# A change to a kernel

A Trainium2 kernel in Tile. Each change is traced through the code before it is run; then its result is given, and at the end why.

## The inputs

From the reference program:

~~~python
D_MODEL = 2048
BATCH = 1
SEQ = 512
DEPTH = 2
CHUNK = 64
QBLOCK = 128
ATT_WIDTH = D_MODEL // 2
DIFF_HEAD_DIM = 64
DIFF_V_DIM = 2 * DIFF_HEAD_DIM
DIFF_HEADS = ATT_WIDTH // DIFF_V_DIM
SSM_WIDTH = D_MODEL // 2
SSM_HEAD_DIM = 64
SSM_HEADS = SSM_WIDTH // SSM_HEAD_DIM
SSM_GROUPS = 2
SSM_STATE = 128
CONV_WIDTH = 4
XBC_WIDTH = SSM_WIDTH + 2 * SSM_GROUPS * SSM_STATE
EVEN_IN = 4 * ATT_WIDTH + SSM_WIDTH + XBC_WIDTH + SSM_HEADS
POOL_WINDOWS = (2, 4, 8, 16)
POOL_WIDTH = D_MODEL
POOL_NGROUPS = len(POOL_WINDOWS)
POOL_GROUP = POOL_WIDTH // POOL_NGROUPS
N_EVEN = (DEPTH + 1) // 2
N_ODD = DEPTH // 2
DEEPNORM_ALPHA = (2.0 * DEPTH) ** 0.25
DEEPNORM_BETA = (8.0 * DEPTH) ** -0.25
LN_EPS = 1e-5
RMS_EPS = 1e-5
kernel_name = "hybrid_diffattn_ssd_pool_deepnorm"
F32 = jnp.float32
_drawn_inputs = setup_inputs
def setup_inputs(seed: int = 0) -> dict:
    key = jax.random.key(seed)
    ks = jax.random.split(key, 24)
    nrm = jax.random.normal
    dt0 = jnp.exp(jax.random.uniform(ks[4], (N_EVEN, SSM_HEADS), F32) * (math.log(0.1) - math.log(0.001))
                  + math.log(0.001))
    mix_w = ATT_WIDTH + SSM_WIDTH
    return {
        "x": nrm(ks[0], (BATCH, SEQ, D_MODEL), F32),
        "ev_w_in": nrm(ks[1], (N_EVEN, D_MODEL, EVEN_IN), F32) * D_MODEL ** -0.5,
        "ev_conv_w": nrm(ks[2], (N_EVEN, CONV_WIDTH, XBC_WIDTH), F32) * CONV_WIDTH ** -0.5,
        "ev_conv_b": 0.01 * nrm(ks[3], (N_EVEN, XBC_WIDTH), F32),
        "ev_dt_bias": dt0 + jnp.log(-jnp.expm1(-dt0)),
        "ev_a_log": jnp.log(jax.random.uniform(ks[5], (N_EVEN, SSM_HEADS), F32, 1.0, 16.0)),
        "ev_d_skip": 1.0 + 0.1 * nrm(ks[6], (N_EVEN, SSM_HEADS), F32),
        "ev_ssm_norm_g": 1.0 + 0.02 * nrm(ks[7], (N_EVEN, SSM_WIDTH), F32),
        "ev_lambda_q1": 0.1 * nrm(ks[8], (N_EVEN, DIFF_HEAD_DIM), F32),
        "ev_lambda_k1": 0.1 * nrm(ks[9], (N_EVEN, DIFF_HEAD_DIM), F32),
        "ev_lambda_q2": 0.1 * nrm(ks[10], (N_EVEN, DIFF_HEAD_DIM), F32),
        "ev_lambda_k2": 0.1 * nrm(ks[11], (N_EVEN, DIFF_HEAD_DIM), F32),
        "ev_subln_g": 1.0 + 0.02 * nrm(ks[12], (N_EVEN, DIFF_V_DIM), F32),
        "ev_w_out": nrm(ks[13], (N_EVEN, mix_w, D_MODEL), F32) * mix_w ** -0.5 * DEEPNORM_BETA,
        "od_w_in": nrm(ks[14], (N_ODD, D_MODEL, 2 * POOL_WIDTH), F32) * D_MODEL ** -0.5,
        "od_w_grp": nrm(ks[15], (N_ODD, POOL_NGROUPS, POOL_GROUP, POOL_GROUP), F32) * POOL_GROUP ** -0.5,
        "od_b_grp": 0.01 * nrm(ks[16], (N_ODD, POOL_NGROUPS, POOL_GROUP), F32),
        "od_scale": 1.0 + 0.02 * nrm(ks[17], (N_ODD, POOL_WIDTH), F32),
        "od_w_out": nrm(ks[18], (N_ODD, POOL_WIDTH, D_MODEL), F32) * POOL_WIDTH ** -0.5 * DEEPNORM_BETA,
        "ln_g": 1.0 + 0.02 * nrm(ks[19], (DEPTH, D_MODEL), F32),
        "ln_b": 0.02 * nrm(ks[20], (DEPTH, D_MODEL), F32),
    }
def setup_inputs(seed=0):
    import zlib
    import numpy as np
    out = dict(_drawn_inputs(seed))
    spreads = {}
    factors = {'ev_conv_b': 8.0,
     'ev_d_skip': 3.557,
     'ev_ssm_norm_g': 8.0,
     'ev_lambda_q1': 4.714,
     'ev_lambda_k1': 8.0,
     'ev_lambda_q2': 8.0,
     'ev_lambda_k2': 2.69,
     'ev_subln_g': 8.0,
     'od_b_grp': 8.0,
     'od_scale': 8.0}
    for name, (base, spread) in spreads.items():
        noise = np.random.default_rng([zlib.crc32(name.encode()), seed]).standard_normal(out[name].shape)
        drawn = base * np.exp(spread * noise) if base else spread * noise
        out[name] = __import__('jax').numpy.asarray(drawn.astype(out[name].dtype))
    for name, factor in factors.items():
        out[name] = (out[name] * factor).astype(out[name].dtype)
    return out
~~~

## The kernel

This version passes the check below.

~~~python
import math
from contextlib import ExitStack
import concourse.bass as bass
import concourse.tile as tile
from concourse import mybir
from concourse._compat import with_exitstack
F32 = mybir.dt.float32
F32R = mybir.dt.float32r
AF = mybir.ActivationFunctionType
ALU = mybir.AluOpType
AX = mybir.AxisListType
PSUM = bass.MemoryType.PSUM
DRAM = bass.MemoryType.DRAM
P = 128
T = 512
D = 2048
NT = T // P
KT = D // P
HEADS = 8
DEPTH = 2
ALPHA = (2.0 * DEPTH) ** 0.25
LAM_INIT = 0.8 - 0.6 * math.exp(-0.3 * 0)
EPS = 1e-5
GROUPS = (346, 346, 348, 512, 512)
WINDOWS = (2, 4, 8, 16)
NEG = -3.0e38
HP = 1000
C_CONVW = 0
C_CONVB = C_CONVW + 48
C_SSMG = C_CONVB + 12
C_SUBG = C_SSMG + 8
C_BGRP = C_SUBG + 1
C_OSC = C_BGRP + 16
C_LN = C_OSC + 16
C_DTB = C_LN + 32
C_ALOG = C_DTB + 16
C_DSK = C_ALOG + 16
C_LAM = C_DSK + 16
C_END = C_LAM + 256
K_ID = 0
K_LE = K_ID + 128
K_GT = K_LE + 128
K_ONE = K_GT + 128
K_INV = K_ONE + 128
K_END = K_INV + 16
class Lane:
    def __init__(self):
        self.gens, self.wait = [], 0.0
    def push(self, gen):
        if not self.gens:
            self.wait = 0.0
        self.gens.append(gen)
    def step(self):
        try:
            self.wait += next(self.gens[0])
        except StopIteration:
            self.gens.pop(0)
    def tick(self, us):
        self.wait -= us
        while self.gens and self.wait <= 0:
            self.step()
    def flush(self):
        while self.gens:
            self.step()
def ts(j):
    return slice(j * P, (j + 1) * P)
@with_exitstack
def hybrid_trunk(ctx: ExitStack, tc: tile.TileContext, xT, xtok, wa, wg, prm, con, lnp, out, dbg=None):
    nc = tc.nc
    consts = ctx.enter_context(tc.tile_pool(name="consts", bufs=1))
    act = ctx.enter_context(tc.tile_pool(name="act", bufs=1))
    wp = ctx.enter_context(tc.tile_pool(name="wp", bufs=3))
    ps = ctx.enter_context(tc.tile_pool(name="ps", bufs=4, space=PSUM))
    dram = ctx.enter_context(tc.tile_pool(name="dram", bufs=1, space=DRAM))
    lane, lane2 = Lane(), Lane()
    def bank(tag, name):
        return ps.tile([P, 512], F32, tag=tag, name=name, bufs={"mm": 4, "aux": 2}[tag])
    def bank2(name):
        return ps.tile([P, 2, 512], F32, tag="sc", name=name, bufs=1)
    def mm3(o, sh, sl, mh, ml, start, stop):
        nc.tensor.matmul(o, sh, mh, start=start, stop=False)
        nc.tensor.matmul(o, sh, ml, start=False, stop=False)
        nc.tensor.matmul(o, sl, mh, start=False, stop=stop)
        us = 3 * mh.free_size() / 2400.0
        lane.tick(us)
        lane2.tick(us)
    def split(hi, lo, src):
        nc.scalar.copy(hi, src)
        nc.vector.tensor_tensor(lo, src, hi.bitcast(F32), ALU.subtract)
    def unit(src, width=1024, out=None):
        with tc.high_priority(offset=HP):
            raw = wp.tile([P, 1024], F32, tag="raw", name="raw")
            hi, lo = out or (wp.tile([P, 1024], F32R, tag="hi", name="hi"), wp.tile([P, 1024], F32R, tag="lo", name="lo"))
            nc.sync.dma_start(raw[:, :width], src)
            split(hi[:, :width], lo[:, :width], raw[:, :width])
        return hi, lo
    def newT(what):
        return ([act.tile([P, T], F32R, tag=f"th{k}", name=f"{what}h{k}") for k in range(KT)],
                [act.tile([P, T], F32R, tag=f"tl{k}", name=f"{what}l{k}") for k in range(KT)])
    def ws_block(o, units, ah, al, c0=0, c1=T):
        for u, src in enumerate(units):
            hi, lo = unit(src)
            for j in range(8):
                k = 8 * u + j
                mm3(o, hi[:, ts(j)], lo[:, ts(j)], ah[k][:, c0:c1], al[k][:, c0:c1], k == 0, k == KT - 1)
    def gate(dst, pt, n=T):
        nc.scalar.activation(dst[:, :n], pt[:, :n], AF.Tanh, scale=0.5)
        nc.vector.scalar_tensor_tensor(dst[:, :n], in0=dst[:, :n], scalar=1.0, in1=pt[:, :n], op0=ALU.add, op1=ALU.mult)
    ua = iter(range(wa.shape[0]))
    def next_units(n):
        return [wa[next(ua)] for _ in range(n)]
    xh, xl = newT("x")
    pr = consts.tile([P, C_END], F32, name="pr")
    kc = consts.tile([P, K_END], F32, name="kc")
    ident = kc[:, K_ID:K_ID + P]
    maskle = kc[:, K_LE:K_LE + P]
    maskgt = kc[:, K_GT:K_GT + P]
    ones = kc[:, K_ONE:K_ONE + P]
    invt = kc[:, K_INV:K_INV + 16]
    nhalf = consts.tile([P, 8], F32, name="nhalf")
    cwb = consts.tile([P, 60], F32, name="cwb")
    subg = consts.tile([P, 1], F32, name="subg")
    osc = consts.tile([P, 16], F32, name="osc")
    gtR = consts.tile([P, P], F32R, name="gtR")
    lamp = consts.tile([P, 2, 64], F32, name="lamp")
    lams = consts.tile([P, 2], F32, name="lams")
    lame = consts.tile([P, 2], F32, name="lame")
    neglam = consts.tile([P, 1], F32, name="neglam")
    nega = consts.tile([P, 16], F32, name="nega")
    def parameters():
        nc.sync.dma_start(pr, prm)
        nc.sync.dma_start(kc, con)
        nc.vector.memset(nhalf, -0.5)
        nc.vector.tensor_scalar(cwb, pr[:, C_CONVW:C_CONVW + 60], 0.5, None, op0=ALU.mult)
        nc.vector.tensor_scalar(subg, pr[:, C_SUBG:C_SUBG + 1], 0.5 * (1.0 - LAM_INIT), None, op0=ALU.mult)
        nc.vector.tensor_scalar(osc, pr[:, C_OSC:C_OSC + 16], 0.5, None, op0=ALU.mult)
        nc.vector.tensor_copy(gtR, maskgt)
        lam4 = pr[:, C_LAM:C_LAM + 256].rearrange("p (a b d) -> p a b d", a=2, b=2)
        nc.vector.tensor_tensor(lamp, lam4[:, :, 0], lam4[:, :, 1], ALU.mult)
        nc.vector.tensor_reduce(lams, lamp, axis=AX.X, op=ALU.add)
        nc.scalar.activation(lame, lams, AF.Exp)
        nc.vector.scalar_tensor_tensor(neglam, in0=lame[:, 1:2], scalar=-LAM_INIT, in1=lame[:, 0:1],
                                       op0=ALU.add, op1=ALU.subtract)
        nc.scalar.activation(nega, pr[:, C_ALOG:C_ALOG + 16], AF.Exp)
        nc.vector.tensor_scalar(nega, nega, -1.0, None, op0=ALU.mult)
    with ExitStack() as l1:
        keep = l1.enter_context(tc.tile_pool(name="keep", bufs=1))
        def xs_group(gi, evac):
            W = GROUPS[gi]
            pt = [bank("mm", f"pg{t}") for t in range(NT)]
            for u in range(8):
                hi, lo = unit(wg[8 * gi + u, :, :2 * W], 2 * W)
                for t in range(NT):
                    for j in range(2):
                        k = 2 * u + j
                        mm3(pt[t][:, :W], xh[k][:, ts(t)], xl[k][:, ts(t)],
                            hi[:, j * W:(j + 1) * W], lo[:, j * W:(j + 1) * W], k == 0, k == KT - 1)
                    if u == 7:
                        evac(t, pt[t])
        with ExitStack() as sd:
            sp = sd.enter_context(tc.tile_pool(name="ssd", bufs=1))
            s2 = sd.enter_context(tc.tile_pool(name="ssd2", bufs=2))
            def conv_silu(o, pt, blk):
                acc = s2.tile([P, T], F32, tag="acc", name="acc")
                w = cwb[:, 4 * blk:4 * blk + 4]
                nc.vector.tensor_scalar(acc, pt, w[:, 3:4], cwb[:, 48 + blk:49 + blk], op0=ALU.mult, op1=ALU.add)
                for s in (1, 2, 3):
                    nc.vector.scalar_tensor_tensor(acc[:, s:], in0=pt[:, :T - s], scalar=w[:, 3 - s:4 - s],
                                                   in1=acc[:, s:], op0=ALU.mult, op1=ALU.add)
                th = s2.tile([P, T], F32, tag="cth", name="cth")
                nc.scalar.activation(th, acc, AF.Tanh)
                nc.vector.scalar_tensor_tensor(o, in0=th, scalar=1.0, in1=acc, op0=ALU.add, op1=ALU.mult)
            bc = [sp.tile([P, T], F32, name=f"bc{i}") for i in range(4)]
            b2 = bank2("pbc")
            pts = [b2[:, 0], b2[:, 1], bank("aux", "pbc2"), bank("aux", "pbc3")]
            xr = [keep.tile([P, NT, 1024], F32, tag=n, name=f"xr{n}") for n in "vy"]
            for u, src in enumerate(next_units(8)):
                parts = 2 if u < 2 else 1
                raw = xr[u // 4][:, u % 4]
                with tc.high_priority(offset=HP):
                    wr = wp.tile([P, 1024], F32, tag="raw", name="raw")
                    hi = wp.tile([P, 1024], F32R, tag="hi", name="hi")
                    lo = wp.tile([P, 1024], F32R, tag="lo", name="lo")
                    for i in range(parts):
                        c = slice(i * 1024 // parts, (i + 1) * 1024 // parts)
                        nc.sync.dma_start(raw[:, c], xT[u][:, c])
                        last = nc.sync.dma_start(wr[:, c], src[:, c])
                    for i in range(parts):
                        c = slice(i * 1024 // parts, (i + 1) * 1024 // parts)
                        for j in (i,) if parts == 2 else (0, 1):
                            split(xh[2 * u + j], xl[2 * u + j], raw[:, j * T:(j + 1) * T])
                        split(hi[:, c], lo[:, c], wr[:, c])
                for j in range(2) if parts == 2 else (None,):
                    for i in range(4):
                        for jj in range(2) if j is None else (j,):
                            k = 2 * u + jj
                            c = slice(jj * 512 + i * P, jj * 512 + (i + 1) * P)
                            mm3(pts[i], hi[:, c], lo[:, c], xh[k], xl[k], k == 0, k == KT - 1)
            with tc.issue_after(last.ins):
                parameters()
            v = keep.tile([P, NT, 1024], F32, tag="v", name="v")
            y = keep.tile([P, NT, 1024], F32, tag="y", name="y")
            for i in range(4):
                conv_silu(bc[i], pts[i], 8 + i)
            bT, cT = bc[:2], bc[2:]
            btok = [sp.tile([P, 3, P], F32, name=f"btok{g}") for g in range(2)]
            cbm = [sp.tile([P, NT, P], F32, name=f"cbm{g}") for g in range(2)]
            def bc_steps():
                yield 12.0
                for g in range(2):
                    pt = bank("aux", "pbt")
                    for c in range(3):
                        nc.tensor.transpose(pt[:, ts(c)], bT[g][:, ts(c)], ident)
                    nc.scalar.copy(btok[g].rearrange("p c n -> p (c n)"), pt[:, :3 * P])
                    pt = bank("aux", "pcb")
                    for c in range(NT):
                        nc.tensor.matmul(pt[:, ts(c)], bT[g][:, ts(c)], cT[g][:, ts(c)], start=True, stop=True)
                    nc.vector.tensor_tensor(cbm[g], pt.rearrange("p (c n) -> p c n", c=NT),
                                            maskle.unsqueeze(1).broadcast_to([P, NT, P]), ALU.mult)
                    yield 3.0
            lane.push(bc_steps())
            dtx = sp.tile([P, NT, 16], F32, name="dtx")
            def ev0(t, pt):
                nc.vector.tensor_tensor(dtx[:, t], pt[:, :16], pr[:, C_DTB:C_DTB + 16], ALU.add)
                nc.scalar.copy(v[:, t, 0:330], pt[:, 16:346])
            xs_group(0, ev0)
            lane.flush()
            def small(name, dt=F32):
                return sp.tile([P, NT, 16], dt, name=name)
            ab, ez, z1, z2, q1, dt, adt = (small(n) for n in ("ab", "ez", "z1", "z2", "q1", "dt", "adt"))
            nc.vector.scalar_tensor_tensor(ab, in0=dtx, scalar=-1.0, in1=dtx, op0=ALU.mult, op1=ALU.max)
            nc.scalar.activation(ez, ab, AF.Exp, scale=-1.0)
            nc.vector.tensor_scalar(z1, ez, 2.0, None, op0=ALU.add)
            nc.vector.reciprocal(z1, z1)
            nc.vector.tensor_tensor(z1, z1, ez, ALU.mult)
            nc.vector.tensor_tensor(z2, z1, z1, ALU.mult)
            nc.vector.tensor_scalar(q1, z2, 2.0 / 19.0, None, op0=ALU.mult)
            for n in (17, 15, 13, 11, 9, 7, 5, 3):
                nc.vector.scalar_tensor_tensor(q1, in0=q1, scalar=2.0 / n, in1=z2, op0=ALU.add, op1=ALU.mult)
            nc.vector.scalar_tensor_tensor(q1, in0=q1, scalar=2.0, in1=z1, op0=ALU.add, op1=ALU.mult)
            nc.vector.scalar_tensor_tensor(dt, in0=dtx, scalar=0.0, in1=q1, op0=ALU.max, op1=ALU.add)
            nc.vector.tensor_tensor(adt, dt, nega.unsqueeze(1).broadcast_to([P, NT, 16]), ALU.mult)
            adh, adl = small("adh", F32R), small("adl", F32R)
            nc.scalar.copy(adh, adt)
            nc.vector.tensor_tensor(adl, adt, adh.bitcast(F32), ALU.subtract)
            ex3 = sp.tile([P, 3, NT, 16], F32, name="ex3")
            def ex_steps():
                yield 6.0
                pt = bank("aux", "pex")
                for i, m in enumerate((maskle, maskgt, ones)):
                    nc.tensor.matmul(pt[:, i * 64:(i + 1) * 64], m, adt.rearrange("p c h -> p (c h)"),
                                     start=True, stop=True)
                nc.scalar.activation(ex3.rearrange("p a c h -> p (a c h)"), pt[:, :192], AF.Exp)
            lane.push(ex_steps())
            def heads(ap):
                return ap.rearrange("p (h d) -> p h d", d=64)
            def bc64(ap):
                return ap.unsqueeze(2).broadcast_to([P, 8, 64])
            state = [None, None]
            def ssd(g, c):
                hs = slice(8 * g, 8 * g + 8)
                ysl = y[:, c, g * 512:(g + 1) * 512]
                xdt = s2.tile([P, 512], F32, tag="xdt", name="xdt")
                nc.vector.tensor_tensor(heads(xdt), heads(ysl), bc64(dt[:, c, hs]), ALU.mult)
                rh = s2.tile([P, 8, P], F32R, tag="rh", name="rh", bufs=1)
                rl = s2.tile([P, 8, P], F32R, tag="rl", name="rl", bufs=1)
                for h in range(8):
                    nc.scalar.activation(rh[:, h], maskle, AF.Copy,
                                         scale=adh.bitcast(F32)[:, c, 8 * g + h:8 * g + h + 1])
                nc.vector.tensor_tensor(rl, adl.bitcast(F32)[:, c, hs].unsqueeze(2).broadcast_to([P, 8, P]),
                                        maskle.unsqueeze(1).broadcast_to([P, 8, P]), ALU.mult)
                yield 5.0
                pg = bank2("pseg")
                for q in range(2):
                    for i, r in enumerate((rh, rl)):
                        nc.tensor.matmul(pg[:, q], gtR, r[:, 4 * q:4 * q + 4].rearrange("p h l -> p (h l)"),
                                         start=(i == 0), stop=(i == 1))
                dec = s2.tile([P, 8, P], F32, tag="dec", name="dec")
                nc.scalar.activation(dec.rearrange("p h l -> p (h l)"), pg.rearrange("p q l -> p (q l)"), AF.Exp)
                nc.vector.tensor_tensor(dec, dec, cbm[g][:, c].unsqueeze(1).broadcast_to([P, 8, P]), ALU.mult)
                nc.vector.tensor_tensor(heads(ysl), heads(ysl), bc64(pr[:, C_DSK + 8 * g:C_DSK + 8 * g + 8]), ALU.mult)
                yield 5.0
                pd = bank("aux", "pd")
                for h in range(8):
                    o = slice(h * 64, (h + 1) * 64)
                    nc.tensor.matmul(pd[:, o], dec[:, h], xdt[:, o], start=True, stop=True)
                nc.vector.tensor_tensor(ysl, ysl, pd, ALU.add)
                if c < NT - 1:
                    nc.vector.tensor_tensor(heads(xdt), heads(xdt), bc64(ex3[:, 1, c, hs]), ALU.mult)
                yield 3.0
                if c > 0:
                    po = bank("aux", "po")
                    nc.tensor.matmul(po, cT[g][:, ts(c)], state[g], start=True, stop=True)
                    tmp = s2.tile([P, 512], F32, tag="tmp", name="tmp", bufs=1)
                    nc.vector.tensor_tensor(heads(tmp), heads(po), bc64(ex3[:, 0, c, hs]), ALU.mult)
                    nc.vector.tensor_tensor(ysl, ysl, tmp, ALU.add)
                if c < NT - 1:
                    pst = bank("aux", "pst")
                    nc.tensor.matmul(pst, btok[g][:, c], xdt, start=True, stop=True)
                    st = s2.tile([P, 512], F32, tag="st", name="st")
                    if c == 0:
                        nc.scalar.copy(st, pst)
                    else:
                        nc.vector.tensor_tensor(heads(st), heads(state[g]), bc64(ex3[:, 2, c, hs]), ALU.mult)
                        nc.vector.tensor_tensor(st, st, pst, ALU.add)
                    state[g] = st
                yield 2.5
            def xs_steps(b, xo):
                yield 7.0
                pt = bank("aux", "pxt")
                for t in range(NT):
                    nc.tensor.transpose(pt[:, ts(t)], xo[:, ts(t)], ident)
                nc.scalar.copy(y[:, :, ts(b)], pt.rearrange("p (t c) -> p t c", t=NT))
                if b % 4 == 3:
                    for c in range(NT):
                        lane2.push(ssd(b // 4, c))
            for b in range(8):
                pt = bank("mm", "pxs")
                ws_block(pt, next_units(2), xh, xl)
                xo = s2.tile([P, T], F32, tag="xo", name="xo")
                conv_silu(xo, pt, b)
                lane.push(xs_steps(b, xo))
            xs_group(1, lambda t, pt: nc.scalar.copy(v[:, t, 330:676], pt[:, :346]))
            xs_group(2, lambda t, pt: nc.scalar.copy(v[:, t, 676:1024], pt[:, :348]))
            lane.flush()
            def ev_z(g):
                def ev(t, pt):
                    th = s2.tile([P, T], F32, tag="cth", name="zth")
                    gate(th, pt)
                    yz = y[:, t, g * 512:(g + 1) * 512]
                    nc.vector.tensor_tensor(yz, yz, th, ALU.mult)
                return ev
            xs_group(3, ev_z(0))
            lane2.flush()
        at = l1.enter_context(tc.tile_pool(name="att1", bufs=1))
        a2 = l1.enter_context(tc.tile_pool(name="att2", bufs=2))
        yTs = at.tile([P, 8, T], F32, name="yTs")
        ssq = at.tile([P, 8], F32, name="ssq")
        def ssm_norm(g):
            for t in range(NT):
                junk = a2.tile([P, T], F32, tag="gth", name="junk")
                nc.scalar.activation(junk, y[:, t, g * 512:(g + 1) * 512], AF.Square,
                                     accum_out=ssq[:, 4 * g + t:4 * g + t + 1])
            rs = a2.tile([P, 4], F32, tag="rs", name="rs")
            nc.vector.tensor_scalar(rs, ssq[:, 4 * g:4 * g + 4], 1.0 / 512.0, 4.0 * EPS, op0=ALU.mult, op1=ALU.add)
            nc.gpsimd.tensor_tensor(rs, rs, nhalf[:, :4], ALU.pow)
            for t in range(NT):
                ysl = y[:, t, g * 512:(g + 1) * 512]
                nc.vector.tensor_scalar(ysl, ysl, rs[:, t:t + 1], None, op0=ALU.mult)
            yield 9.0
            for c in range(4):
                b = 4 * g + c
                pt = bank("aux", "pyt")
                for t in range(NT):
                    nc.tensor.transpose(pt[:, ts(t)], y[:, t, ts(b)], ident)
                nc.scalar.activation(yTs[:, b], pt, AF.Copy, scale=pr[:, C_SSMG + b:C_SSMG + b + 1])
                yield 1.5
        def ev_z1(t, pt):
            th = a2.tile([P, T], F32, tag="gth", name="zth")
            gate(th, pt)
            yz = y[:, t, 512:1024]
            nc.vector.tensor_tensor(yz, yz, th, ALU.mult)
        lane.push(ssm_norm(0))
        xs_group(4, ev_z1)
        lane.push(ssm_norm(1))
        yTa = [None]
        LOW, UPP = slice(0, 64), slice(64, 128)
        def k_block():
            pk = bank("mm", "pk")
            ws_block(pk, next_units(2), xh, xl)
            kS = a2.tile([P, 2, T], F32R, tag="kS", name="kS")
            nc.scalar.copy(kS[LOW, 0], pk[LOW])
            nc.scalar.copy(kS[UPP, 1], pk[UPP])
            nc.vector.tensor_tensor(kS[UPP, 0], pk[LOW], kS[LOW, 0].bitcast(F32), ALU.subtract)
            nc.vector.tensor_tensor(kS[LOW, 1], pk[UPP], kS[UPP, 1].bitcast(F32), ALU.subtract)
            return kS
        def q_block():
            pq = bank("mm", "pq")
            ws_block(pq, next_units(2), xh, xl)
            qH = a2.tile([P, 2, T], F32R, tag="qH", name="qH")
            qL = a2.tile([P, 2, T], F32R, tag="qL", name="qL")
            for m, (own, oth) in enumerate(((LOW, UPP), (UPP, LOW))):
                nc.scalar.activation(qH[own, m], pq[own], AF.Copy, scale=0.125)
                nc.scalar.activation(qH[oth, m], pq[own], AF.Copy, scale=0.125)
                nc.vector.scalar_tensor_tensor(qL[own, m], in0=pq[own], scalar=0.125, in1=qH[own, m].bitcast(F32),
                                               op0=ALU.mult, op1=ALU.subtract)
                nc.vector.tensor_copy(qL[oth, m], qL[own, m].bitcast(F32))
            return qH, qL
        gts = {}
        def g_block(h):
            pg = bank("mm", "pgt")
            ws_block(pg, next_units(2), xh, xl)
            gt = a2.tile([P, T], F32, tag="gt", name="gt")
            gate(gt, pg)
            gts[h] = gt
        def attention(h, kS, qH, qL):
            st = a2.tile([P, 3, NT, 2], F32, tag="st", name="st")
            pms = {}
            def scores(i):
                ke = (i + 1) * P
                n = max(256, ke)
                pt = bank2("psc")
                for m in range(2):
                    nc.tensor.matmul(pt[:, m, :n], qH[:, m, ts(i)], kS[:, m, :n], start=True, stop=False)
                    nc.tensor.matmul(pt[:, m, :n], qL[:, m, ts(i)], kS[:, m, :n], start=False, stop=True)
                nc.vector.memset(pt[LOW, :, ke - 64:ke], NEG)
                nc.vector.tensor_reduce(st[:, 0, i], pt[:, :, :ke], axis=AX.X, op=ALU.max, negate=True)
                pm = a2.tile([P, 2, T], F32, tag="pm", name="pm")
                for m in range(2):
                    nc.scalar.activation(pm[:, m, :ke], pt[:, m, :ke], AF.Exp, bias=st[:, 0, i, m:m + 1], scale=1.0,
                                         accum_out=st[:, 1, i, m:m + 1])
                ci = st[:, 2, i, 0:1]
                nc.vector.reciprocal(ci, st[:, 1, i, 1:2])
                nc.vector.scalar_tensor_tensor(ci, in0=st[:, 1, i, 0:1], scalar=neglam, in1=ci, op0=ALU.mult, op1=ALU.mult)
                nc.vector.scalar_tensor_tensor(pm[:, 0, :ke], in0=pm[:, 1, :ke], scalar=ci, in1=pm[:, 0, :ke],
                                               op0=ALU.mult, op1=ALU.add)
                pms[i] = pm
            def turn(i):
                ke = (i + 1) * P
                pt = bank("aux", "pat")
                for kb in range(i + 1):
                    nc.tensor.transpose(pt[:, ts(kb)], pms[i][:, 0, ts(kb)], ident)
                aT = a2.tile([P, T], F32, tag="aT", name="aT")
                nc.scalar.copy(aT[:, :ke], pt[:, :ke])
                pms[i] = aT
            def values(i):
                for kb in range(i + 1):
                    nc.tensor.matmul(pav[:, ts(i)], pms[i][:, ts(kb)], v[:, kb, ts(h)], start=(kb == 0), stop=(kb == i))
            yield 2.5
            scores(0)
            yield 3.5
            scores(1)
            yield 3.5
            turn(0)
            scores(2)
            pav = bank("aux", "pav")
            yield 2.0
            values(0)
            yield 2.0
            turn(1)
            yield 2.0
            values(1)
            scores(3)
            yield 2.0
            turn(2)
            yield 2.0
            values(2)
            yield 3.0
            turn(3)
            yield 2.0
            values(3)
            ss = a2.tile([P, 2, NT], F32, tag="ss", name="ss")
            for i in range(NT):
                junk = a2.tile([P, T], F32, tag="gth", name="junk")
                nc.scalar.activation(junk[:, :P], pav[:, ts(i)], AF.Square, accum_out=ss[:, 0, i:i + 1])
            s0 = st[:, 1, :, 0]
            nc.vector.scalar_tensor_tensor(ss[:, 1], in0=s0, scalar=EPS, in1=s0, op0=ALU.mult, op1=ALU.mult)
            nc.vector.scalar_tensor_tensor(ss[:, 0], in0=ss[:, 0], scalar=1.0 / P, in1=ss[:, 1], op0=ALU.mult, op1=ALU.add)
            nc.gpsimd.tensor_tensor(ss[:, 0], ss[:, 0], nhalf[:, :4], ALU.pow)
            o = a2.tile([P, NT, P], F32, tag="o", name="o")
            nc.vector.tensor_tensor(o, pav.rearrange("p (i e) -> p i e", i=NT),
                                    ss[:, 0].unsqueeze(2).broadcast_to([P, NT, P]), ALU.mult)
            yield 4.0
            while h not in gts:
                yield 0.5
            pt = bank("aux", "pot")
            for i in range(NT):
                nc.tensor.transpose(pt[:, ts(i)], o[:, i], ident)
            if yTa[0] is None:
                yTa[0] = keep.tile([P, HEADS, T], F32, tag="y", name="yTa")
            nc.vector.scalar_tensor_tensor(yTa[0][:, h], in0=pt, scalar=subg, in1=gts[h], op0=ALU.mult, op1=ALU.mult)
        for h in range(HEADS):
            kS = k_block()
            qH, qL = q_block()
            lane.push(attention(h, kS, qH, qL))
            if h > 0:
                g_block(h - 1)
        g_block(HEADS - 1)
        yh, yl = newT("y")
        x1d = dram.tile([NT, P, D], F32, name="x1d")
        def y_ready(k):
            if k < 8:
                if k >= 6:
                    lane.flush()
                split(yh[k], yl[k], yTa[0][:, k])
            else:
                split(yh[k], yl[k], yTs[:, k - 8])
        un = next_units(48)
        ks = list(range(8, 16)) + list(range(8))
        first = [bank("mm", f"po{t}") for t in range(NT)]
        for u in range(8):
            hi, lo = unit(un[u])
            for j in range(2):
                y_ready(ks[2 * u + j])
            for t in range(NT):
                for j in range(2):
                    k = ks[2 * u + j]
                    mm3(first[t], yh[k][:, ts(t)], yl[k][:, ts(t)], hi[:, j * 512:(j + 1) * 512],
                        lo[:, j * 512:(j + 1) * 512], u + j == 0, u == 7 and j == 1)
        if dbg is not None and "yTa" in dbg:
            nc.sync.dma_start(dbg["yTa"], yTa[0])
            nc.sync.dma_start(dbg["yTs"], yTs)
    def out_mm(pt, t, u, ah, al, ks, hi, lo):
        for j in range(2):
            k = ks[2 * u + j]
            mm3(pt, ah[k][:, ts(t)], al[k][:, ts(t)], hi[:, j * 512:(j + 1) * 512],
                lo[:, j * 512:(j + 1) * 512], u + j == 0, u == 7 and j == 1)
    def out_cols(toks, units, ah, al, ks, evac):
        pt = {t: bank("mm", f"po{t}") for t in toks}
        for u in range(8):
            hi, lo = unit(units[u])
            for t in toks:
                out_mm(pt[t], t, u, ah, al, ks, hi, lo)
                if u == 7:
                    evac(t, pt[t])
    def moments(pool, stt):
        mv = pool.tile([P, 2], F32, tag="mv", name="mv", bufs=4)
        nc.vector.bn_aggr(mv, stt)
        rstd = pool.tile([P, 1], F32, tag="rstd", name="rstd", bufs=4)
        nc.vector.tensor_scalar(rstd, mv[:, 1:2], EPS, None, op0=ALU.add)
        nc.gpsimd.tensor_tensor(rstd, rstd, nhalf[:, :1], ALU.pow)
        return mv[:, 0:1], rstd
    def cs(cg):
        return slice(cg * 512, (cg + 1) * 512)
    with ExitStack() as l2:
        x1p = l2.enter_context(tc.tile_pool(name="x1p", bufs=1))
        x1h = [x1p.tile([P, 4, T], F32R, name=f"x1h{k}") for k in range(4)]
        x1l = [x1p.tile([P, 4, T], F32R, name=f"x1l{k}") for k in range(4)]
        oc = tc.tile_pool(name="oc", bufs=1)
        ocp = oc.__enter__()
        xp = [ocp.tile([P, D], F32, name=f"xp{t}") for t in range(NT)]
        stt = [ocp.tile([P, 4, 6], F32, name=f"bst{t}") for t in range(NT)]
        for cg in range(4):
            for t in range(NT):
                nc.sync.dma_start(xp[t][:, cs(cg)], xtok[t][:, cs(cg)])
        def evac1(cg):
            def ev(t, pt):
                xs = xp[t][:, cs(cg)]
                nc.vector.scalar_tensor_tensor(xs, in0=xs, scalar=ALPHA, in1=pt, op0=ALU.mult, op1=ALU.add)
                nc.vector.bn_stats(stt[t][:, cg], xs)
            return ev
        def ln1(t):
            mu, rstd = moments(ocp, stt[t])
            for cg in range(4):
                xs = xp[t][:, cs(cg)]
                nc.vector.tensor_scalar(xs, xs, mu, rstd, op0=ALU.subtract, op1=ALU.mult)
            for cg in range(4):
                yield 3.0 if t < 2 else 2.2
                xs = xp[t][:, cs(cg)]
                nc.gpsimd.dma_start(x1d[t][:, cs(cg)], xs)
                pt = bank("aux", "px1")
                for j in range(4):
                    nc.tensor.transpose(pt[:, ts(j)], xs[:, ts(j)], ident)
                z = ocp.tile([P, T], F32, tag="z", name="z", bufs=2)
                for j in range(4):
                    k = 4 * cg + j
                    g, b = pr[:, C_LN + k:C_LN + k + 1], pr[:, C_LN + 16 + k:C_LN + 17 + k]
                    if j % 2:
                        nc.scalar.activation(z[:, ts(j)], pt[:, ts(j)], AF.Identity, scale=g, bias=b)
                    else:
                        nc.vector.tensor_scalar(z[:, ts(j)], pt[:, ts(j)], g, b, op0=ALU.mult, op1=ALU.add)
                split(x1h[cg][:, :, ts(t)], x1l[cg][:, :, ts(t)], z.rearrange("p (j t) -> p j t", j=4))
        for t in range(NT):
            evac1(0)(t, first[t])
        out_cols(range(4), un[8:16], yh, yl, ks, evac1(1))
        for i, toks in enumerate(((0, 1), (2, 3))):
            for cg in (2, 3):
                out_cols(toks, un[16 * i + 8 * cg:16 * i + 8 * cg + 8], yh, yl, ks, evac1(cg))
            for t in toks:
                lane.push(ln1(t))
        X1H = [x1h[k // 4][:, k % 4] for k in range(KT)]
        X1L = [x1l[k // 4][:, k % 4] for k in range(KT)]
        def vblock(dst, units, c0, c1):
            pt = bank("mm", "pv")
            ws_block(pt[:, :c1 - c0], units, X1H, X1L, c0, c1)
            nc.scalar.copy(dst[:, c0:c1], pt[:, :c1 - c0])
        def gblock(gt, units, c0, c1):
            pt = bank("mm", "pg2")
            ws_block(pt[:, :c1 - c0], units, X1H, X1L, c0, c1)
            gate(gt[:, c0:c1], pt, c1 - c0)
        vu = [next_units(2) for _ in range(4)]
        gu = [next_units(2) for _ in range(4)]
        v0 = [act.tile([P, T], F32, tag=f"tl{8 + c}", name=f"v0_{c}") for c in range(4)]
        g0 = [act.tile([P, T], F32, tag=f"th{8 + c}", name=f"g0_{c}") for c in range(4)]
        for c in range(4):
            vblock(v0[c], vu[c], 0, 256)
        for c in range(4):
            gblock(g0[c], gu[c], 0, 256)
        lane.flush()
        oc.__exit__(None, None, None)
        pp = l2.enter_context(tc.tile_pool(name="pool1", bufs=1))
        p2 = l2.enter_context(tc.tile_pool(name="pool2", bufs=2))
        y2h, y2l = [None] * KT, [None] * KT
        for g, w in enumerate(WINDOWS):
            plh = [pp.tile([P, T], F32R, tag=f"plh{c}", name=f"plh{c}") for c in range(4)]
            pll = [pp.tile([P, T], F32R, tag=f"pll{c}", name=f"pll{c}") for c in range(4)]
            def pool_block(c, vp, pad):
                s, step = vp, 1
                while step < w:
                    n = p2.tile([P, T + 16], F32, tag="ps", name="wsum", bufs=3)
                    lo = 2 * step - 1 if pad else step
                    nc.vector.tensor_tensor(n[:, lo:T + pad], s[:, lo:T + pad], s[:, lo - step:T + pad - step], ALU.add)
                    if not pad:
                        nc.vector.tensor_copy(n[:, :step], s[:, :step])
                    s, step = n, 2 * step
                pl = p2.tile([P, T], F32, tag="ps", name="pl", bufs=3)
                nc.vector.scalar_tensor_tensor(pl, in0=s[:, pad:pad + T], scalar=1.0 / w, in1=vp[:, pad:pad + T],
                                               op0=ALU.mult, op1=ALU.subtract)
                nc.vector.tensor_tensor(pl[:, :w - 1], s[:, pad:pad + w - 1], invt[:, :w - 1], ALU.mult)
                nc.vector.tensor_tensor(pl[:, :w - 1], pl[:, :w - 1], vp[:, pad:pad + w - 1], ALU.subtract)
                split(plh[c], pll[c], pl)
            if g == 0:
                gts = g0
                for c in range(4):
                    vblock(v0[c], vu[c], 256, T)
                    pool_block(c, v0[c], 0)
                for c in range(4):
                    gblock(g0[c], gu[c], 256, T)
            else:
                vu = [next_units(2) for _ in range(4)]
                gu = [next_units(2) for _ in range(4)]
                gts = [pp.tile([P, T], F32, tag=f"gt{c}", name=f"gt{c}") for c in range(4)]
                for c in range(4):
                    vp = p2.tile([P, T + 16], F32, tag="vp", name="vp")
                    nc.vector.memset(vp[:, :16], 0.0)
                    vblock(vp[:, 16:], vu[c], 0, T)
                    pool_block(c, vp, 16)
                for c in range(4):
                    gblock(gts[c], gu[c], 0, T)
            for u in range(2):
                hi, lo = unit(next_units(1)[0])
                for dd in range(2):
                    d = 2 * u + dd
                    k = 4 * g + d
                    pt = bank("mm", "pgr")
                    for c in range(4):
                        o = slice((dd * 4 + c) * P, (dd * 4 + c + 1) * P)
                        mm3(pt, hi[:, o], lo[:, o], plh[c], pll[c], c == 0, c == 3)
                    y2 = p2.tile([P, T], F32, tag="ps", name="y2", bufs=3)
                    nc.vector.scalar_tensor_tensor(y2, in0=pt, scalar=pr[:, C_BGRP + k:C_BGRP + k + 1], in1=gts[d],
                                                   op0=ALU.add, op1=ALU.mult)
                    y2h[k] = act.tile([P, T], F32R, tag=f"th{k}", name=f"y2h{k}")
                    y2l[k] = act.tile([P, T], F32R, tag=f"tl{k}", name=f"y2l{k}")
                    nc.scalar.activation(y2h[k], y2, AF.Copy, scale=osc[:, k:k + 1])
                    nc.vector.scalar_tensor_tensor(y2l[k], in0=y2, scalar=osc[:, k:k + 1], in1=y2h[k].bitcast(F32),
                                                   op0=ALU.mult, op1=ALU.subtract)
    with tc.tile_pool(name="oe", bufs=1) as oe:
        xp = [oe.tile([P, D], F32, name=f"xq{t}") for t in range(NT)]
        stt = [oe.tile([P, 4, 6], F32, name=f"bst{t}") for t in range(NT)]
        g1 = [oe.tile([P, D], F32, name=f"lnb{i}") for i in range(2)]
        g0 = [oe.tile([P, D], F32, tag=f"w{i}", name=f"lna{i}") for i in range(2)]
        def residual():
            for cg in range(4):
                c = cs(cg)
                for i in range(2):
                    nc.sync.dma_start(g0[i][:, c], lnp[0, i, c].partition_broadcast(P))
                    nc.vector.tensor_scalar(g0[i][:, c], g0[i][:, c], ALPHA, None, op0=ALU.mult)
                for t in range(NT):
                    nc.sync.dma_start(xp[t][:, c], x1d[t][:, c])
                    nc.vector.tensor_tensor(xp[t][:, c], xp[t][:, c], g0[0][:, c], ALU.mult)
                    nc.vector.tensor_tensor(xp[t][:, c], xp[t][:, c], g0[1][:, c], ALU.add)
                    yield 4.0
            for cg in range(4):
                for i in range(2):
                    nc.sync.dma_start(g1[i][:, cs(cg)], lnp[1, i, cs(cg)].partition_broadcast(P))
                    yield 2.0
        def evac2(cg):
            def ev(t, pt):
                xs = xp[t][:, cs(cg)]
                nc.vector.tensor_tensor(xs, xs, pt, ALU.add)
                nc.vector.bn_stats(stt[t][:, cg], xs)
            return ev
        lane.push(residual())
        un = next_units(32)
        ks = list(range(16))
        for cg in range(3):
            out_cols(range(4), un[8 * cg:8 * cg + 8], y2h, y2l, ks, evac2(cg))
        lane.flush()
        us = []
        for u in range(8):
            if u < 5:
                w = oe.tile([P, 2, 1024], F32R, tag=f"w{u}", name=f"wl{u}")
                us.append(unit(un[24 + u], out=(w[:, 0], w[:, 1])))
            else:
                us.append(unit(un[24 + u]))
        for t in range(NT):
            pt = bank("mm", "pol")
            for u in range(8):
                out_mm(pt, t, u, y2h, y2l, ks, *us[u])
            evac2(3)(t, pt)
            mu, rstd = moments(oe, stt[t])
            for cg in range(4):
                xs = xp[t][:, cs(cg)]
                nc.vector.scalar_tensor_tensor(xs, in0=xs, scalar=mu, in1=g1[0][:, cs(cg)],
                                               op0=ALU.subtract, op1=ALU.mult)
                nc.vector.scalar_tensor_tensor(xs, in0=xs, scalar=rstd, in1=g1[1][:, cs(cg)],
                                               op0=ALU.mult, op1=ALU.add)
                nc.sync.dma_start(out[0, ts(t), cs(cg)], xs)
def _pack(inputs):
    import numpy as np
    f = lambda n: np.asarray(inputs[n])
    x = f("x")[0]
    w1, wo1 = f("ev_w_in")[0], f("ev_w_out")[0]
    w2, wgp, wo2 = f("od_w_in")[0], f("od_w_grp")[0], f("od_w_out")[0]
    def slab(w, kp):
        n = w.shape[1]
        return [w[256 * u:256 * u + 256].reshape(2, P, n).transpose(1, 0, 2).reshape(P, 2 * n) for u in kp]
    def ws(w, c0):
        a = w[:, c0:c0 + P].reshape(2, 8, P, P).transpose(0, 2, 1, 3).reshape(2, P, 1024)
        return [a[0], a[1]]
    ua = slab(w1[:, 6144:6656], range(8))
    for b in range(8):
        ua += ws(w1, 5120 + P * b)
    for h in range(HEADS):
        ua += ws(w1, 1024 + P * h) + ws(w1, P * h)
        if h > 0:
            ua += ws(w1, 3072 + P * (h - 1))
    ua += ws(w1, 3072 + P * (HEADS - 1))
    for cg in (0, 1, 2, 3, 2, 3):
        ua += slab(wo1[:, 512 * cg:512 * cg + 512], (4, 5, 6, 7, 0, 1, 2, 3))
    for g in range(4):
        for o in (0, 2048):
            for c in range(4):
                ua += ws(w2, o + 512 * g + P * c)
        a = wgp[g].reshape(4, P, 2, 2, P).transpose(2, 1, 3, 0, 4).reshape(2, P, 1024)
        ua += [a[0], a[1]]
    for cg in range(4):
        ua += slab(wo2[:, 512 * cg:512 * cg + 512], range(8))
    wa = np.stack(ua)
    wv = np.concatenate([w1[:, 6656:6672], w1[:, 2048:3072], w1[:, 4096:5120]], axis=1)
    wg = np.zeros((40, P, 1024), wa.dtype)
    c0 = 0
    for gi, n in enumerate(GROUPS):
        for u, a in enumerate(slab(wv[:, c0:c0 + n], range(8))):
            wg[8 * gi + u, :, :2 * n] = a
        c0 += n
    def chan(a):
        return a.reshape(-1, P).T
    def rows(a):
        return np.broadcast_to(a.reshape(1, -1), (P, a.size))
    prm = np.concatenate([
        f("ev_conv_w")[0].reshape(4, 12, P).transpose(2, 1, 0).reshape(P, 48),
        chan(f("ev_conv_b")[0]), chan(f("ev_ssm_norm_g")[0]), chan(f("ev_subln_g")[0]),
        chan(f("od_b_grp")[0]), chan(f("od_scale")[0]), chan(f("ln_g")[0]), chan(f("ln_b")[0]),
        rows(f("ev_dt_bias")[0]), rows(f("ev_a_log")[0]), rows(f("ev_d_skip")[0]),
        rows(f("ev_lambda_q1")[0]), rows(f("ev_lambda_k1")[0]),
        rows(f("ev_lambda_q2")[0]), rows(f("ev_lambda_k2")[0])], axis=1)
    r = np.arange(P)
    con = np.concatenate([
        np.eye(P), r[:, None] <= r[None, :], r[:, None] > r[None, :], np.ones((P, P)),
        np.broadcast_to(1.0 / np.arange(1, 17), (P, 16))], axis=1).astype(np.float32)
    xT = x.T.reshape(8, 2, P, T).transpose(0, 2, 1, 3).reshape(8, P, 1024)
    lnp = np.stack([f("ln_g"), f("ln_b")], axis=1)
    return {"xT": xT, "xtok": x.reshape(NT, P, D), "wa": wa, "wg": wg, "prm": prm, "con": con, "lnp": lnp}
def kernel(**inputs):
    import numpy as np
    import concourse.bacc as bacc
    from concourse.bass_utils import run_bass_kernel_spmd
    nc = bacc.Bacc("TRN2", target_bir_lowering=False, num_devices=1)
    arrays, args = {}, []
    for name, a in _pack(inputs).items():
        a = np.ascontiguousarray(a)
        arrays[f"in_{name}"] = a
        args.append(nc.dram_tensor(f"in_{name}", a.shape, mybir.dt.from_np(a.dtype), kind="ExternalInput").ap())
    args.append(nc.dram_tensor("out", (1, T, D), F32, kind="ExternalOutput").ap())
    with tile.TileContext(nc) as tc:
        hybrid_trunk(tc, *args)
    r = run_bass_kernel_spmd(nc, [arrays], core_ids=[0])
    return r.results[0]["out"]
~~~

## The check

Each version is built for the chip and then run in the instruction-level simulator with its race detector on. The run must end, and the outputs must be finite and agree with the reference within bounds. A version can fail by a data race, a semaphore race, a deadlock, NaN or inf, wrong values, a read of memory that it has not written, or a refusal by the build. The simulator fills memory that was never written with NaN and refuses most reads of bytes that still belong to an earlier tile. Tile gives a tile its slot at its first write; tiles of one tag take their slots in the order in which the code first writes them, while other ready work may be reordered; a deadlock over slots is found when the kernel is built. The race detector takes semaphore waits and drains, with what follows from them, as order. Queue order serves between TensorE's matmuls and transposes, except in the row-tile case below; on another engine it does not order a compute instruction's write after an earlier compute instruction's read, whatever the distance. It also counts as data races, when nothing orders them, two engines on one PSUM bank and 32-partition quadrant, reads included; two matmuls from different row tiles of one tiling mode into one bank and quadrant; and two Pool instructions in which different Q7 cores both read or both write the same 16 partitions, the cores being counted from each operand's start partition. A wait on an engine's compute instruction covers its earlier compute instructions. Most reads of SBUF or PSUM bytes last written under another tensor's name are refused, padding included.

## Change 1, to the kernel above

~~~diff
--- before.py
+++ after.py
@@ -172,6 +172,10 @@
                 nc.vector.scalar_tensor_tensor(o, in0=th, scalar=1.0, in1=acc, op0=ALU.add, op1=ALU.mult)
             bc = [sp.tile([P, T], F32, name=f"bc{i}") for i in range(4)]
             b2 = bank2("pbc")
+            warm = sp.tile([P, T], F32R, name="warm")
+            nc.vector.memset(warm, 0.0)
+            for i in range(9):
+                nc.tensor.matmul(b2[:, 0], warm[:, :P], warm, start=True, stop=True)
             pts = [b2[:, 0], b2[:, 1], bank("aux", "pbc2"), bank("aux", "pbc3")]
             xr = [keep.tile([P, NT, 1024], F32, tag=n, name=f"xr{n}") for n in "vy"]
             for u, src in enumerate(next_units(8)):
@@ -545,7 +549,7 @@
                 xs = xp[t][:, cs(cg)]
                 nc.vector.tensor_scalar(xs, xs, mu, rstd, op0=ALU.subtract, op1=ALU.mult)
             for cg in range(4):
-                yield 3.0 if t < 2 else 2.2
+                yield 4.0
                 xs = xp[t][:, cs(cg)]
                 nc.gpsimd.dma_start(x1d[t][:, cs(cg)], xs)
                 pt = bank("aux", "px1")
@@ -566,6 +570,7 @@
         for i, toks in enumerate(((0, 1), (2, 3))):
             for cg in (2, 3):
                 out_cols(toks, un[16 * i + 8 * cg:16 * i + 8 * cg + 8], yh, yl, ks, evac1(cg))
+            lane.flush()
             for t in toks:
                 lane.push(ln1(t))
         X1H = [x1h[k // 4][:, k % 4] for k in range(KT)]
~~~

### Trace

1. Hunks in order.
 - Hunk 1: a new SBUF tile `warm`, [128, 512] F32R, in pool `ssd` under its own tag; one VectorE memset of it; nine TensorE matmuls from it into `b2[:, 0]`, the first bank of the two-bank PSUM tile of tag `sc`.
 - Hunk 2: the pause inside `ln1` becomes 4.0 instead of 3.0 or 2.2. Only emission points move.
 - Hunk 3: `lane.flush()` after the column groups of each token pair, before `lane.push(ln1(t))`.

2. Operands of hunk 1. `warm[:, :P]` is stationary, K=128 by M=128. `warm` is moving, 128 by 512. The output is 512 fp32 = 2048 bytes, exactly one bank, within the limit the Trainium skill gives for one matmul. Both operands have the same dtype, as with `hi` and `xh` in `mm3`. The memset fills all 512 columns of all 128 partitions under the name `warm` before the first read, so no NaN fill is read.

3. Is a memset straight into F32R accepted? Every other F32R tile is filled by a copy, an activation, a subtract or another arithmetic op that rounds on output; the other memsets (`nhalf`, `vp`, the score mask) write F32. The value 0.0 has the same bits rounded or not, and the output dtype is declared F32R. The Trainium skill does not say that memset excludes this dtype. This stays a residual risk with no printed line deciding it.

4. Does the warm-up spoil the sums in `pts[0]`? The nine matmuls have `start=True, stop=True` and leave zeros with bits set in bank 0 of `b2`. Later `mm3(pts[0], ...)` at k=0 begins with `start=True`, which clears the bits of that bank and overwrites. At k=1 to 15 start is False and sums add. `pts[1]` is `b2[:, 1]`, another bank, untouched. All writers are TensorE with full 128-row operands, so there are no separate row tiles; the Trainium skill states that matmuls start and complete in program order. The write-after-write on one tile keeps the scheduler from moving the real group ahead. Only then does `conv_silu(bc[0], pts[0], 8)` read. The suspicion closes at the k == 0 start flag.

5. Slots. `b2` takes the only `sc` slot at its first write, now warm matmul 0 rather than the k=0 product; nothing earlier holds `sc`. The matmuls wait only for the memset, which waits for nothing. No cycle arises; `pseg` still comes after `conv_silu` has read both halves.

6. SBUF growth is 2 KiB. During the ssd phase: act 32 × 2 = 64 KiB, wp 3 × 12 = 36, keep 32, ssd 18.25 + 2, ssd2 38, consts about 5.3. The total is about 195.6 KiB against roughly 208 usable. The pool closes with `sd`, so later phases do not carry it.

7. Hunk 3, trip i=0. The attention generators were flushed by `y_ready` at k=6 and k=7, so the lane is empty; the flush does nothing. ln1(0) and ln1(1) are pushed with wait 0.

8. Trip i=1. `out_cols((2, 3))` runs twice: 2 × 8 × 2 × 2 = 64 `mm3`, each 3 × 512 / 2400 = 0.64 µs, about 41 µs of ticks. ln1(0) and ln1(1) ask for 8 × 4.0 = 32 µs. They run out inside, and the flush would finish them anyway. Could `vblock(v0[c], vu[c], 0, 256)` read columns of `x1h` not yet written? Columns 0:256 belong to tokens 0 and 1, whose `split` lines are all emitted by the flush. This closes more firmly than the pause count would.

9. ln1(2) and ln1(3) then also take 32 µs, beside eight half-width blocks of 16 `mm3` at 0.32 µs, about 41 µs. The later `lane.flush()` precedes `oc.__exit__` and the reads of columns 256:512. Each ln1 is pushed after all four `evac1` of its token, so `bn_stats` is complete. The `px1` banks use tag `aux`, the blocks tag `mm`; z has two slots, each first written and read within one step, so no generator holds one across a pause.

10. `x1d` writes are still emitted before `residual()` reads them, with Tile's dependency on the DRAM tile.

11. Weighing: the riskiest new access is the nine zero writes into the bank of `pts[0]`; the k == 0 `start=True` closes it. The reordered lane work is closed by the two flushes. What remains is the F32R memset at build. The forecast is a pass.

Verdict before the run: it passes the check (chance of passing: 77 in 100).

### Result

The version was refused by the build.

~~~text
AssertionError: memset: ap has dtype dt.float32r, which MEMSET cannot write (the compiler back end fails NEFF generation with NCC_IXCG864, an ISA check); memset a float32 bitcast of the access pattern instead, ap.bitcast(dt.float32), which fills it with the constant's float32 bits (a float32r matmul truncates the low 12 mantissa bits of whatever the tile holds)
  line 772, in kernel: hybrid_trunk(tc, *args)
  line 176, in hybrid_trunk: nc.vector.memset(warm, 0.0)
~~~

## Trying a fix

The message says that MEMSET cannot write float32r, and its line 176 is `nc.vector.memset(warm, 0.0)`, added by the first hunk. `warm` is declared F32R, so the memset gets a float32r output. Step 3 raised this question but left it open and forecast a pass. The tile has to stay F32R for the nine matmuls; only the memset's view must be float32. A bitcast supplies that on the same tile: 0.0 is all zero bits, so truncating the low 12 mantissa bits changes nothing. The other memsets, on `nhalf`, `vp[:, :16]` and the PSUM score slice, write F32 already, so no other printed place has the slip.

~~~diff
--- before.py
+++ after.py
@@ -174,5 +174,5 @@
             b2 = bank2("pbc")
             warm = sp.tile([P, T], F32R, name="warm")
-            nc.vector.memset(warm, 0.0)
+            nc.vector.memset(warm.bitcast(F32), 0.0)
             for i in range(9):
                 nc.tensor.matmul(b2[:, 0], warm[:, :P], warm, start=True, stop=True)
~~~

The memset then writes float32 to the same bytes of `warm`, all 512 columns on 128 partitions, and `adh.bitcast(F32)` shows that a whole F32R tile takes a bitcast. No tile or byte of SBUF is added. The risk left is a fault hidden behind this refusal: the matmuls reading bytes written through a bitcast, or the moved emission points of `ln1`. The message itself proposes this form, and the flushes keep the order, so a pass is likely. Chance of passing: 88 in 100.

The patched version passed the check.

The run confirms the bitcast: the build accepts it and the outputs agree with the reference; the patched version was not run on a chip. The patch cures the fault and gives up nothing. No run tested the lane changes alone. "The tile has to stay F32R" is false: `ex_steps` multiplies F32 tiles, so two F32 operands would also serve. The forecast of a pass is step 11's, not step 3's.

## Why change 1 failed

The deciding rule comes from the message: MEMSET cannot write a float32r operand, whatever the constant. The builder asserts this when the memset line is traced, before the nine warm-up matmuls and before anything in the other hunks.

Before the change no memset met an F32R operand: F32R tiles were filled by copies, activations and arithmetic ops, such as `nc.vector.tensor_copy(gtR, maskgt)`.

On a chip. The build refuses this version, so no program exists and nothing reaches a chip.

The trace in hindsight. Step 3 asked the right question about `nc.vector.memset(warm, 0.0)` but answered it by the value, "The value 0.0 has the same bits rounded or not", and left it as "a residual risk". The printed code gave a strong hint: the memsets touch F32 only, F32R tiles come from ops that compute or copy, and VectorE and ScalarE reads of F32R tiles go through `bitcast(F32)`. A memset of F32R was thus the one new pairing of instruction and dtype, and it deserved more weight than a pass at 77. Step 11 was wrong to call the nine zero writes "the riskiest new access": the access that failed is the memset before them.

Step 4 holds for the patched version: the k == 0 product overwrites the zeros in `b2[:, 0]`.

To carry over. When a change adds a memset of a tile, check the dtype of the operand as the instruction sees it: MEMSET cannot write float32r, and a constant of zero does not exempt it.
